# A change to a kernel

A Trainium2 kernel in Tile. Each change is traced through the code before it is run; then its result is given, and at the end why.

## The inputs

From the reference program:

~~~python
D_MODEL = 1024
BATCH = 1
SEQ = 256
DEPTH = 2
HEAD_DIM = 64
N_FOX = 6
N_DSA = 5
N_SB = 5
N_IDX_HEADS = 8
IDX_DIM = 64
TOPK_MAX = 256
N_MEM = 256
N_CA_HEADS = 4
CA_HEAD_DIM = 128
D_FF = 2816
ROPE_THETA = 10000.0
Q_BLOCK = 128
NORM_EPS = 1e-6
N_BRANCH = 3
HALF_STEP = 0.5
FGATE_BIAS_OFFSET = 3.0
FOX_W = N_FOX * HEAD_DIM
DSA_W = N_DSA * HEAD_DIM
SB_W = N_SB * HEAD_DIM
CA_W = N_CA_HEADS * CA_HEAD_DIM
IN_SPLITS = (3 * FOX_W, N_FOX, 3 * DSA_W, N_IDX_HEADS * IDX_DIM, IDX_DIM, N_IDX_HEADS, 3 * SB_W, N_BRANCH * D_MODEL)
D_IN = 3 * FOX_W + N_FOX + 3 * DSA_W + N_IDX_HEADS * IDX_DIM + IDX_DIM + N_IDX_HEADS + 3 * SB_W + N_BRANCH * D_MODEL
kernel_name = 'hybrid_fox_dsa_stickbreak_macaron_trunk'
_drawn_inputs = setup_inputs
def setup_inputs(seed: int = 0) -> dict:
    key = jax.random.key(seed)
    ks = jax.random.split(key, 24)
    f32 = jnp.float32
    def dense(k, shape):
        return jax.random.normal(k, shape, f32) * (shape[-2] ** -0.5)
    def gain(k, shape):
        return 1.0 + 0.02 * jax.random.normal(k, shape, f32)
    return {
        'x': jax.random.normal(ks[0], (BATCH, SEQ, D_MODEL), f32),
        'mem': jax.random.normal(ks[1], (BATCH, N_MEM, D_MODEL), f32),
        'positions': jnp.broadcast_to(jnp.arange(SEQ, dtype=jnp.int32), (BATCH, SEQ)),
        'ffn1_norm': gain(ks[2], (DEPTH, D_MODEL)),
        'ffn1_w_gu': dense(ks[3], (DEPTH, D_MODEL, 2 * D_FF)),
        'ffn1_w_down': dense(ks[4], (DEPTH, D_FF, D_MODEL)),
        'mix_norm': gain(ks[5], (DEPTH, D_MODEL)),
        'w_in': dense(ks[6], (DEPTH, D_MODEL, D_IN)),
        'b_fgate': FGATE_BIAS_OFFSET + 0.1 * jax.random.normal(ks[7], (DEPTH, N_FOX), f32),
        'w_fox_out': dense(ks[8], (DEPTH, FOX_W, D_MODEL)),
        'w_dsa_out': dense(ks[9], (DEPTH, DSA_W, D_MODEL)),
        'w_sb_out': dense(ks[10], (DEPTH, SB_W, D_MODEL)),
        'w_out': dense(ks[11], (DEPTH, D_MODEL, D_MODEL)),
        'ca_norm': gain(ks[12], (DEPTH, D_MODEL)),
        'mem_norm': gain(ks[13], (DEPTH, D_MODEL)),
        'ca_w_q': dense(ks[14], (DEPTH, D_MODEL, CA_W)),
        'ca_w_kv': dense(ks[15], (DEPTH, D_MODEL, 2 * CA_W)),
        'ca_w_o': dense(ks[16], (DEPTH, CA_W, D_MODEL)),
        'ffn2_norm': gain(ks[17], (DEPTH, D_MODEL)),
        'ffn2_w_gu': dense(ks[18], (DEPTH, D_MODEL, 2 * D_FF)),
        'ffn2_w_down': dense(ks[19], (DEPTH, D_FF, D_MODEL)),
        'final_norm': gain(ks[20], (D_MODEL,)),
    }
def setup_inputs(seed=0):
    import zlib
    import numpy as np
    out = dict(_drawn_inputs(seed))
    spreads = {}
    factors = {'ffn1_norm': 2.901,
     'b_fgate': 33.328,
     'ca_norm': 8.0,
     'mem_norm': 8.0,
     'ffn2_norm': 4.002,
     'final_norm': 8.746}
    for name, (base, spread) in spreads.items():
        noise = np.random.default_rng([zlib.crc32(name.encode()), seed]).standard_normal(out[name].shape)
        drawn = base * np.exp(spread * noise) if base else spread * noise
        out[name] = __import__('jax').numpy.asarray(drawn.astype(out[name].dtype))
    for name, factor in factors.items():
        out[name] = (out[name] * factor).astype(out[name].dtype)
    return out
~~~

## The kernel

This version passes the check below.

~~~python
from contextlib import ExitStack
import numpy as np
import concourse.bass as bass
import concourse.tile as tile
from concourse import mybir
from concourse._compat import with_exitstack
F32 = mybir.dt.float32
F32R = mybir.dt.float32r
I32 = mybir.dt.int32
AF = mybir.ActivationFunctionType
OP = mybir.AluOpType
AX = mybir.AxisListType
PSUM = bass.MemoryType.PSUM
L, D, S, FF, NM = 2, 1024, 256, 2816, 256
KD = D // 128
KF = FF // 128
NFOX, NDSA, NSB, NIDX, NCA = 6, 5, 5, 8, 4
FOX0, FOXF = 0, 1152
DSA0 = 1158
IQ0, IK0, IW0 = 2118, 2630, 2694
SB0 = 2702
G0 = 3662
NEG = -1.0e30
GONE = -3.0e38
EPS = 1e-6
@with_exitstack
def trunk(ctx: ExitStack, tc: tile.TileContext, x, mem, positions, ffn1_norm, ffn1_w_gu, ffn1_w_down,
          mix_norm, w_in, b_fgate, w_fox_out, w_dsa_out, w_sb_out, w_out, ca_norm, mem_norm, ca_w_q,
          ca_w_kv, ca_w_o, ffn2_norm, ffn2_w_gu, ffn2_w_down, final_norm, inv_freq, out):
    nc = tc.nc
    PE, ACT, DVE, POOL, SP = nc.tensor, nc.scalar, nc.vector, nc.gpsimd, nc.sync
    consts = ctx.enter_context(tc.tile_pool(name="consts", bufs=1))
    wts = ctx.enter_context(tc.tile_pool(name="wts", bufs=1))
    acts = ctx.enter_context(tc.tile_pool(name="acts", bufs=1))
    psum = ctx.enter_context(tc.tile_pool(name="psum", bufs=1, space=PSUM))
    def acc_ps():
        return psum.tile([128, 512], F32, name="acc", bufs=3)
    def qk_ps():
        return psum.tile([128, 512], F32, name="qk", bufs=2)
    def tr_ps():
        return psum.tile([128, 512], F32, name="tr", bufs=2)
    def o_ps():
        return psum.tile([128, 256], F32, name="ops", bufs=1)
    tabs = {"load": None, "ops": []}
    def table(name):
        with ExitStack() as es:
            for i in tabs["ops"]:
                es.enter_context(tc.issue_after(i.ins))
            tabs["load"] = ACT.preload_act_table_set(name)
        tabs["ops"] = []
    def tact(*a, **k):
        with tc.issue_after(tabs["load"].ins):
            i = ACT.activation(*a, **k)
        tabs["ops"].append(i)
    LNEXP, SILU, SIGM = "natural_log_exp_and_others", "silu_and_others", "sigmoid_and_others"
    table(LNEXP)
    share = {"pool": 0, "n": 0, "high": "ACT"}
    def groups(nk, per):
        n = -(-nk // per)
        base, r = divmod(nk, n)
        return [base + (i < r) for i in range(n)]
    def sub_split(lo, raw, h):
        share["n"] += 1
        eng = POOL if share["pool"] and share["n"] % share["pool"] == 0 else DVE
        eng.tensor_tensor(lo, raw, h.bitcast(F32), op=OP.subtract)
    def load_w(cols, first=None):
        n = sum(c.shape[1] for c in cols)
        rows = cols[0].shape[0]
        res = []
        k0 = 0
        for g in first or groups(-(-rows // 128), 2048 // n):
            full = min(g, rows // 128 - k0)
            rest = min(128, rows - (k0 + full) * 128) if full < g else 0
            raw = wts.tile([128, 2048], F32, name="wraw", bufs=3)
            rv = raw[:, :g * n].rearrange("p (k n) -> p k n", n=n)
            c0 = 0
            for c in cols:
                cs = slice(c0, c0 + c.shape[1])
                if full:
                    SP.dma_start(rv[:, :full, cs],
                                 c[k0 * 128:(k0 + full) * 128].rearrange("(k p) n -> p k n", p=128))
                if rest:
                    SP.dma_start(rv[:rest, full, cs], c[(k0 + full) * 128:])
                c0 += c.shape[1]
            k1 = 0
            for gg in groups(g, 1024 // n):
                h = wts.tile([128, 1024], F32R, name="wh", bufs=5)
                lo = wts.tile([128, 1024], F32R, name="wl", bufs=5)
                for p, a, b in ((128, k1, min(k1 + gg, full)), (rest, max(k1, full), k1 + gg)):
                    if b > a and p:
                        r = raw[:p, a * n:b * n]
                        o = slice((a - k1) * n, (b - k1) * n)
                        if share["high"] == "DVE":
                            DVE.tensor_copy(h[:p, o], r)
                        else:
                            ACT.activation(h[:p, o], r, AF.Copy)
                        sub_split(lo[:p, o], r, h[:p, o])
                for j in range(gg):
                    p = 128 if k1 + j < full else rest
                    res.append((h[:p, j * n:(j + 1) * n], lo[:p, j * n:(j + 1) * n]))
                k1 += gg
            k0 += g
        return res
    def mm3(ps, a, b, first, last):
        PE.matmul(ps, a[0], b[0], start=first, stop=False)
        PE.matmul(ps, a[0], b[1], start=False, stop=False)
        PE.matmul(ps, a[1], b[0], start=False, stop=last)
    def cols(w, s):
        return [v[:, s * 128:(s + 1) * 128] for v in w]
    def split(h, lo, src):
        ACT.activation(h, src, AF.Copy)
        DVE.tensor_tensor(lo, src, h.bitcast(F32), op=OP.subtract)
    def masked(t, fill, pattern, base, cm, cmp=OP.is_ge):
        POOL.affine_select(t, t, pattern=pattern, compare_op=cmp, fill=fill, base=base, channel_multiplier=cm)
    ones = consts.tile([128, 128], F32, name="ones")
    ident = consts.tile([128, 128], F32, name="ident")
    triones = consts.tile([128, 256], F32, name="triones")
    negu = consts.tile([128, 128], F32R, name="negu")
    negones = consts.tile([128, 128], F32R, name="negones")
    cmask = consts.tile([128, 384], F32, name="cmask")
    smask = consts.tile([128, 384], F32, name="smask")
    sel = consts.tile([128, NFOX, 128], F32R, name="sel")
    cneg = consts.tile([128, 256], F32R, name="cneg")
    gcol = consts.tile([128, 80], F32, name="gcol")
    cosf = consts.tile([128, 2, 64], F32, name="cosf")
    sinf = consts.tile([128, 2, 64], F32, name="sinf")
    bfg = consts.tile([128, L, NFOX], F32, name="bfg")
    xT = [consts.tile([128, S], F32, name=f"xT{k}") for k in range(KD)]
    xh = [consts.tile([128, S], F32R, name=f"xh{k}") for k in range(KD)]
    xl = [consts.tile([128, S], F32R, name=f"xl{k}") for k in range(KD)]
    xg = list(zip(xh, xl))
    def bcast(src, dims):
        return bass.AP(tensor=src.tensor, offset=src.offset, ap=[[0, 128]] + dims)
    def newton(r, ps, m, a, b):
        DVE.tensor_scalar(m, ps, 1.0 / D, EPS, op0=OP.mult, op1=OP.add)
        tact(a, m, AF.Ln)
        tact(b, a, AF.Exp, scale=-0.5)
        DVE.tensor_tensor(a, b, b, op=OP.mult)
        DVE.scalar_tensor_tensor(a, a, -0.5, m, op0=OP.mult, op1=OP.mult)
        DVE.scalar_tensor_tensor(r, a, 1.5, b, op0=OP.add, op1=OP.mult)
    def stats(sq):
        ps = tr_ps()
        PE.matmul(ps[:, :256], ones, sq, start=True, stop=True)
        for t in range(2):
            PE.matmul(ps[:, 256 + t:257 + t], sq[:, t * 128:(t + 1) * 128], ones[:, 0:1], start=True, stop=True)
        m = acts.tile([128, 258], F32, name="rs_m", bufs=1)
        a = acts.tile([128, 258], F32, name="rs_a", bufs=1)
        b = acts.tile([128, 258], F32, name="rs_b", bufs=1)
        r = acts.tile([128, 258], F32, name="rs_r", bufs=2)
        newton(r, ps[:, :258], m, a, b)
        return r
    sqacc = [None]
    def prep(k, src, h, lo, gi):
        scaled(k, src, h, lo, gi)
        square(k, src)
    def scaled(k, src, h, lo, gi):
        g = gcol[:, gi * 8 + k:gi * 8 + k + 1]
        ACT.activation(h, src, AF.Copy, scale=g)
        DVE.scalar_tensor_tensor(lo, src, g, h.bitcast(F32), op0=OP.mult, op1=OP.subtract)
    def square(k, src):
        sq = acts.tile([128, S], F32, name="sq", bufs=2)
        ACT.activation(sq, src, AF.Square)
        if k == 0:
            sqacc[0] = sq
        else:
            n = acts.tile([128, S], F32, name="sqa", bufs=2)
            POOL.tensor_tensor(n, sqacc[0], sq, op=OP.add)
            sqacc[0] = n
    GI = {"ffn1": 0, "mix": 2, "ca": 4, "ffn2": 6, "mem": 8}
    def rb2(r):
        return r[:, None, :256].to_broadcast([128, 2, 256])
    def transposed(src, k, bank=tr_ps):
        ps = bank()
        for j in range(2):
            for t in range(2):
                PE.transpose(ps[:, j * 256 + t * 128:j * 256 + (t + 1) * 128],
                             src[t][:, (k + j) * 128:(k + j + 1) * 128], ident)
        return ps
    POOL.memset(ident, 1.0)
    masked(ident, 0.0, [[-1, 128]], 0, 1, OP.is_equal)
    with tc.tile_pool(name="start", bufs=1) as st:
        xin = [st.tile([128, D], F32, name=f"xin{t}") for t in range(2)]
        gr = [st.tile([16 * n, 128], F32, name=f"gr{n}") for n in (1, 4)]
        for t in range(2):
            SP.dma_start(xin[t], x[0, t * 128:(t + 1) * 128, :])
        norms = (ffn1_norm, mix_norm, ca_norm, ffn2_norm, mem_norm)
        for i, nrm in enumerate(norms):
            ACT.dma_start(gr[0] if i == 0 else gr[1][(i - 1) * 16:i * 16, :],
                          nrm.rearrange("l (k p) -> (l k) p", p=128))
        ps = o_ps()
        PE.transpose(ps[:, :16], gr[0], ident[:16, :16])
        DVE.tensor_copy(gcol[:, :16], ps[:, :16])
        pss = [transposed(xin, k, (tr_ps, qk_ps)[k // 4]) for k in range(0, KD, 2)]
        xps = [p[:, j * 256:(j + 1) * 256] for p in pss for j in range(2)]
        for k in range(KD):
            scaled(k, xps[k], xh[k], xl[k], GI["ffn1"])
        for k in range(KD):
            DVE.tensor_copy(xT[k], xps[k])
            square(k, xT[k])
        ps = o_ps()
        PE.transpose(ps[:, :64], gr[1], ident[:64, :64])
        DVE.tensor_copy(gcol[:, 16:], ps[:, :64])
    POOL.memset(ones, 1.0)
    def late_constants(st):
        POOL.memset(triones, 1.0)
        masked(triones[:, :128], 0.0, [[1, 128]], 0, -1)
        POOL.memset(cmask, 0.0)
        POOL.memset(smask, 0.0)
        for c in (0, 256):
            masked(cmask[:, c:c + 128], NEG, [[-1, 128]], 0, 1)
            masked(smask[:, c:c + 128], NEG, [[1, 128]], -1, -1)
        selr = st.tile([128, NFOX, 128], F32, name="selr")
        selb = st.tile([128, NFOX, 128], F32, name="selb")
        for t, b in ((selr, 0), (selb, -32)):
            POOL.memset(t, 1.0)
            masked(t, 0.0, [[-1, NFOX], [0, 128]], b, 1, OP.is_equal)
        DVE.tensor_tensor(sel, selr, selb, op=OP.add)
        z = st.tile([128, 256], F32, name="zero")
        POOL.memset(z, 0.0)
        DVE.tensor_copy(cneg, z)
        n1 = st.tile([128, 128], F32, name="n1")
        POOL.memset(n1, -1.0)
        DVE.tensor_copy(negones, n1)
        n2 = st.tile([128, 128], F32, name="n2")
        POOL.memset(n2, -1.0)
        masked(n2, 0.0, [[-1, 128]], 0, 1)
        DVE.tensor_copy(negu, n2)
        pos = st.tile([128, 2], I32, name="pos")
        with nc.allow_non_contiguous_dma(reason="256 positions as columns"):
            POOL.dma_start(pos, positions.rearrange("o (t p) -> p (o t)", p=128))
        ifq = st.tile([128, 32], F32, name="ifq")
        POOL.dma_start(ifq, bcast(inv_freq, [[1, 32]]))
        POOL.dma_start(bfg, bcast(b_fgate, [[NFOX, L], [1, NFOX]]))
        posf = st.tile([128, 2], F32, name="posf")
        DVE.tensor_copy(posf, pos)
        ang = st.tile([128, 2, 32], F32, name="ang")
        for t in range(2):
            DVE.tensor_scalar(ang[:, t], ifq, posf[:, t:t + 1], None, op0=OP.mult)
        MAGIC = 12582912.0
        kk = st.tile([128, 2, 32], F32, name="kk")
        kh = st.tile([128, 2, 32], F32, name="kh")
        TWO_PI = 2.0 * np.pi
        DVE.tensor_scalar(kk, ang, float(np.float32(1.0 / TWO_PI)), MAGIC, op0=OP.mult, op1=OP.add)
        DVE.tensor_scalar(kk, kk, -MAGIC, None, op0=OP.add)
        DVE.tensor_scalar(kh, kk, 1.0 / 4096.0, MAGIC, op0=OP.mult, op1=OP.add)
        DVE.tensor_scalar(kh, kh, -MAGIC, 4096.0, op0=OP.add, op1=OP.mult)
        DVE.tensor_tensor(kk, kk, kh, op=OP.subtract)
        def cut(v, bits):
            u = 2.0 ** (np.floor(np.log2(v)) - bits + 1)
            return np.floor(v / u) * u
        c1 = 6.28125
        c2 = cut(TWO_PI - c1, 11)
        c3 = cut(TWO_PI - c1 - c2, 11)
        c4 = TWO_PI - c1 - c2 - c3
        for c in (c1, c2, c3, c4):
            for q in (kh, kk):
                DVE.scalar_tensor_tensor(ang, q, -float(np.float32(c)), ang, op0=OP.mult, op1=OP.add)
        PI_LO = 3.1415925
        HALF_PI = float(np.float32(np.pi / 2))
        DVE.tensor_scalar(kk, ang, HALF_PI, -float(np.float32(TWO_PI)), op0=OP.is_gt, op1=OP.mult)
        DVE.scalar_tensor_tensor(kk, ang, HALF_PI, kk, op0=OP.add, op1=OP.add)
        for dst, a in ((sinf, ang), (cosf, kk)):
            DVE.tensor_scalar(a, a, PI_LO, -PI_LO, op0=OP.min, op1=OP.max)
            tact(dst[:, :, 32:], a, AF.Sin)
        DVE.tensor_copy(cosf[:, :, :32], cosf[:, :, 32:])
        DVE.tensor_scalar(sinf[:, :, :32], sinf[:, :, 32:], -1.0, None, op0=OP.mult)
    def ffn(l, w_gu, w_down, next_gain):
        share["pool"] = 0
        first = next_gain == GI["mix"]
        r = stats(sqacc[0])
        table(SILU)
        with tc.tile_pool(name="ffn", bufs=1) as fp:
            hT = []
            for p in range(KF // 2):
                share["pool"] = 2 if first and p < 2 else 0
                wg = load_w([w_gu[l][:, p * 256:(p + 1) * 256]], (2, 2, 4) if first and p == 0 else None)
                wu = load_w([w_gu[l][:, FF + p * 256:FF + (p + 1) * 256]])
                for s in range(2):
                    ps = acc_ps()
                    for i, w in enumerate((wg, wu)):
                        for k in range(KD):
                            mm3(ps[:, i * 256:(i + 1) * 256], cols(w[k], s), xg[k], k == 0, k == KD - 1)
                    gu = fp.tile([128, 2, S], F32, name="gu", bufs=2)
                    DVE.tensor_tensor(gu, ps.rearrange("p (i n) -> p i n", i=2), rb2(r), op=OP.mult)
                    sg = fp.tile([128, S], F32, name="sg", bufs=2)
                    tact(sg, gu[:, 0], AF.Silu)
                    hm = fp.tile([128, S], F32, name="hm", bufs=2)
                    POOL.tensor_tensor(hm, sg, gu[:, 1], op=OP.mult)
                    f = 2 * p + s
                    h = fp.tile([128, S], F32R, name=f"hh{f}")
                    lo = fp.tile([128, S], F32R, name=f"hl{f}")
                    split(h, lo, hm)
                    hT.append((h, lo))
            if next_gain is None:
                return last_down(l, w_down, hT, fp)
            if first:
                late_constants(fp)
            for p in range(KD // 2):
                pss = [acc_ps() for _ in range(2)]
                k0 = 0
                for g in groups(KF, 8):
                    w = load_w([w_down[l][k0 * 128:(k0 + g) * 128, p * 256:(p + 1) * 256]])
                    for k in range(g):
                        for s in range(2):
                            mm3(pss[s][:, :256], cols(w[k], s), hT[k0 + k], k0 + k == 0, k0 + k == KF - 1)
                    k0 += g
                for s in range(2):
                    d = 2 * p + s
                    DVE.scalar_tensor_tensor(xT[d], pss[s][:, :256], 0.5, xT[d], op0=OP.mult, op1=OP.add)
                    prep(d, xT[d], xh[d], xl[d], next_gain)
    def last_down(l, w_down, hT, fp):
        table(LNEXP)
        xt = fp.tile([128, 2, D], F32, name="xtok")
        yt = fp.tile([128, 2, D], F32, name="ytok")
        gfin = fp.tile([128, D], F32, name="gfin")
        POOL.dma_start(gfin, bcast(final_norm, [[1, D]]))
        for t in range(2):
            for k in range(0, KD, 4):
                ps = tr_ps()
                for j in range(4):
                    PE.transpose(ps[:, j * 128:(j + 1) * 128], xT[k + j][:, t * 128:(t + 1) * 128], ident)
                ACT.activation(xt[:, t, k * 128:(k + 4) * 128], ps, AF.Copy)
        blocks = ((0, 512), (512, 256), (768, 256))
        ssq = fp.tile([128, 2, 3], F32, name="ssq")
        for i, (c0, n) in enumerate(blocks):
            pss = [acc_ps()[:, :n] for _ in range(2)]
            k0 = 0
            for g in groups(KF, 2048 // n):
                w = load_w([w_down[l][k0 * 128:(k0 + g) * 128, c0:c0 + n]])
                for k in range(g):
                    for t in range(2):
                        mm3(pss[t], cols(hT[k0 + k], t), w[k], k0 + k == 0, k0 + k == KF - 1)
                k0 += g
            for t in range(2):
                xs = xt[:, t, c0:c0 + n]
                DVE.scalar_tensor_tensor(xs, pss[t], 0.5, xs, op0=OP.mult, op1=OP.add)
                junk = fp.tile([128, 512], F32, name="junk", bufs=1)
                ACT.activation(junk[:, :n], xs, AF.Square, accum_out=ssq[:, t, i:i + 1])
                DVE.tensor_tensor(yt[:, t, c0:c0 + n], xs, gfin[:, c0:c0 + n], op=OP.mult)
        tt = [fp.tile([128, 2], F32, name=f"tt{i}") for i in range(5)]
        DVE.tensor_reduce(tt[0], ssq, axis=AX.X, op=OP.add)
        newton(tt[1], tt[0], tt[2], tt[3], tt[4])
        for c in range(2):
            cs = slice(c * 512, (c + 1) * 512)
            DVE.tensor_scalar(yt[:, 0, cs], yt[:, 0, cs], tt[1][:, 0:1], None, op0=OP.mult)
            ACT.activation(yt[:, 1, cs], yt[:, 1, cs], AF.Copy, scale=tt[1][:, 1:2])
            for t in range(2):
                (SP, ACT)[t].dma_start(out[0, t * 128:(t + 1) * 128, cs], yt[:, t, cs])
    Q0, Q1 = (0, 128), (128, 384)
    def mixer_cross(l):
        share["pool"] = 3
        table(LNEXP)
        r = stats(sqacc[0])
        W = w_in[l]
        with tc.tile_pool(name="mix", bufs=1) as mp:
            def t1(dt=F32):
                return mp.tile([128, S], dt, name="t1", bufs=16)
            def t2(dt=F32):
                return mp.tile([128, 2, S], dt, name="t2", bufs=12)
            def w384():
                return mp.tile([128, 384], F32, name="w384", bufs=5)
            def osplit(ps, n):
                h = mp.tile([128, S], F32R, name="osp", bufs=18)
                lo = mp.tile([128, S], F32R, name="osp", bufs=18)
                split(h[:n], lo[:n], ps[:n])
                return (h[:n], lo[:n])
            def proj_tok(c0, n, bank=acc_ps):
                w = load_w([W[:, c0:c0 + n]])
                pss = [bank() for _ in range(2)]
                for k in range(KD):
                    for t in range(2):
                        mm3(pss[t][:, :n], cols(xg[k], t), w[k], k == 0, k == KD - 1)
                return [p[:, :n] for p in pss]
            def proj_feat(cls, bank=acc_ps):
                w = load_w([W[:, a:b] for a, b in cls])
                ps = bank()
                for s in range(sum(b - a for a, b in cls) // 128):
                    for k in range(KD):
                        mm3(ps[:, s * 256:(s + 1) * 256], cols(w[k], s), xg[k], k == 0, k == KD - 1)
                return ps
            rc = [r[:, 256 + t:257 + t] for t in range(2)]
            rc8 = mp.tile([128, 2], F32, name="rc8")
            DVE.tensor_scalar(rc8, r[:, 256:258], 0.125, None, op0=OP.mult)
            def rope(ps, t, nh, scal, dst):
                v = ps.rearrange("p (h d) -> p h d", d=64)
                b = mp.tile([128, 5, 64], F32, name="rb", bufs=2)
                half = [128, nh, 32]
                DVE.scalar_tensor_tensor(dst, v, scal, cosf[:, t, None, :].to_broadcast([128, nh, 64]),
                                         op0=OP.mult, op1=OP.mult)
                DVE.scalar_tensor_tensor(b[:, :nh, :32], v[:, :, 32:], scal,
                                         sinf[:, t, None, :32].to_broadcast(half), op0=OP.mult, op1=OP.mult)
                DVE.scalar_tensor_tensor(b[:, :nh, 32:], v[:, :, :32], scal,
                                         sinf[:, t, None, 32:].to_broadcast(half), op0=OP.mult, op1=OP.mult)
                POOL.tensor_tensor(dst, dst, b[:, :nh], op=OP.add)
            def to_feat(src, n):
                res = []
                for c0 in range(0, n, 256):
                    ps = tr_ps()
                    m = min(256, n - c0)
                    ws = [min(128, m - j * 128) for j in range(-(-m // 128))]
                    for j, w in enumerate(ws):
                        for t in range(2):
                            PE.transpose(ps[:w, j * 256 + t * 128:j * 256 + (t + 1) * 128],
                                         src[t][:, c0 + j * 128:c0 + j * 128 + w], ident)
                    for j, w in enumerate(ws):
                        o = t1()
                        ACT.activation(o[:w], ps[:w, j * 256:(j + 1) * 256], AF.Copy)
                        res.append(o)
                return res
            it = [mp.tile([128, 10, 64], F32, name="it", bufs=2) for _ in range(2)]
            w8 = mp.tile([128, 2, NIDX], F32, name="w8")
            pss = proj_tok(IQ0, 320)
            for t in range(2):
                rope(pss[t], t, 5, rc[t], it[t][:, 0:5])
            pss = proj_tok(IQ0 + 320, 264, qk_ps)
            for t in range(2):
                DVE.tensor_scalar(w8[:, t], pss[t][:, 256:264], rc[t], float(np.float32(8 ** -0.5)) * 0.125,
                                  op0=OP.mult, op1=OP.mult)
                rope(pss[t][:, :256], t, 4, rc[t], it[t][:, 5:9])
                POOL.tensor_copy(it[t][:, 9], it[t][:, 8])
            iT = to_feat([v.rearrange("p h d -> p (h d)") for v in it], 640)
            sc = [mp.tile([128, c1 - c0], F32, name=f"sc{t}") for t, (c0, c1) in enumerate((Q0, Q1))]
            for h in range(NIDX):
                b = 64 * (h % 2)
                q = iT[h // 2]
                ps = qk_ps()
                PE.matmul(ps[:, 0:128], q[b:b + 64, 0:128], iT[4][b:b + 64, 0:128], start=True, stop=True)
                PE.matmul(ps[:, 128:384], q[b:b + 64, 128:256], iT[4][b:b + 64, :], start=True, stop=True)
                rl = w384()
                ACT.activation(rl, ps[:, :384], AF.Relu)
                for t, (c0, c1) in enumerate((Q0, Q1)):
                    DVE.scalar_tensor_tensor(sc[t], rl[:, c0:c1], w8[:, t, h:h + 1],
                                             cmask[:, c0:c1] if h == 0 else sc[t], op0=OP.mult, op1=OP.add)
            dmask = mp.tile([128, 384], F32, name="dmask")
            for t, (c0, c1) in enumerate((Q0, Q1)):
                for i in range(8):
                    m8 = mp.tile([128, 8], F32, name="m8", bufs=2)
                    DVE.max(m8, sc[t])
                    DVE.match_replace(sc[t], m8, sc[t], GONE)
                DVE.tensor_scalar(dmask[:, c0:c1], sc[t], -2.0e38, NEG, op0=OP.is_gt, op1=OP.mult)
            POOL.tensor_tensor(dmask, dmask, cmask, op=OP.add)
            def softmax_pv(lg, v, h, ot, b):
                nm = mp.tile([128, 2], F32, name="nm", bufs=4)
                sm = mp.tile([128, 2], F32, name="sm", bufs=4)
                p = lg
                for t, (c0, c1) in enumerate((Q0, Q1)):
                    DVE.tensor_reduce(nm[:, t:t + 1], lg[:, c0:c1], axis=AX.X, op=OP.max, negate=True)
                    tact(p[:, c0:c1], lg[:, c0:c1], AF.Exp, bias=nm[:, t:t + 1], accum_out=sm[:, t:t + 1])
                rs = mp.tile([128, 2], F32, name="rsm", bufs=4)
                DVE.reciprocal(rs, sm)
                for t, (c0, c1) in enumerate((Q0, Q1)):
                    DVE.tensor_scalar(p[:, c0:c1], p[:, c0:c1], rs[:, t:t + 1], None, op0=OP.mult)
                ps = tr_ps()
                for j in range(3):
                    PE.transpose(ps[:, j * 128:(j + 1) * 128], p[:, j * 128:(j + 1) * 128], ident)
                pT = w384()
                ACT.activation(pT, ps[:, :384], AF.Copy)
                pv(ot, b, v, h, pT[:, 0:256], pT[:, 256:384])
            def pv(ot, b, v, h, p0, p1):
                o = ot[b:b + 64, :]
                PE.matmul(o, v[0][:, h * 64:(h + 1) * 64], p0, start=True, stop=False)
                PE.matmul(o[:, 128:256], v[1][:, h * 64:(h + 1) * 64], p1, start=False, stop=True)
            def tok_v(pss, n):
                res = []
                for t in range(2):
                    v = mp.tile([128, 384], F32, name="vtok", bufs=4)
                    ACT.activation(v[:, :n], pss[t][:, :n], AF.Copy, scale=rc[t])
                    res.append(v)
                return res
            fqk = []
            for c in range(3):
                ps = proj_feat([(FOX0 + c * 256, FOX0 + (c + 1) * 256)])
                for s in range(2):
                    o = t1()
                    DVE.scalar_tensor_tensor(o, ps[:, s * 256:(s + 1) * 256], 0.125 if 2 * c + s < 3 else 1.0,
                                             r[:, :256], op0=OP.mult, op1=OP.mult)
                    fqk.append(o)
            pss = proj_tok(768, 390)
            fv = tok_v(pss, 384)
            y = mp.tile([128, 2, NFOX], F32, name="fy")
            for t in range(2):
                DVE.scalar_tensor_tensor(y[:, t], pss[t][:, 384:390], rc[t], bfg[:, l], op0=OP.mult, op1=OP.add)
            ay = mp.tile([128, 2, NFOX], F32, name="fay")
            lf = mp.tile([128, 2, NFOX], F32, name="lf")
            nlf = mp.tile([128, 2, NFOX], F32, name="nlf")
            ACT.activation(ay, y, AF.Abs)
            tact(ay, ay, AF.Exp, scale=-1.0)
            tact(ay, ay, AF.Ln, bias=1.0)
            DVE.scalar_tensor_tensor(lf, y, 0.0, ay, op0=OP.min, op1=OP.subtract)
            DVE.tensor_scalar(nlf, lf, -1.0, None, op0=OP.mult)
            ps = tr_ps()
            PE.matmul(ps[:NFOX, :256], nlf[:, 0], triones, start=True, stop=False)
            PE.matmul(ps[:NFOX, 128:256], nlf[:, 1], triones[:, :128], start=False, stop=True)
            PE.matmul(ps[:, 256:256 + NFOX], triones[:, :128], lf[:, 0], start=True, stop=True)
            PE.matmul(ps[:, 264:264 + NFOX], ones, lf[:, 0], start=True, stop=False)
            PE.matmul(ps[:, 264:264 + NFOX], triones[:, :128], lf[:, 1], start=False, stop=True)
            cq = mp.tile([128, 2, 8], F32, name="cq")
            for t in range(2):
                DVE.tensor_copy(cq[:, t, :NFOX], ps[:, 256 + 8 * t:256 + 8 * t + NFOX])
            ACT.activation(cneg[:NFOX], ps[:NFOX, :256], AF.Copy)
            DVE.tensor_tensor(cneg[32:32 + NFOX], ps[:NFOX, :256], cneg[:NFOX].bitcast(F32), op=OP.subtract)
            ofox = []
            for h in range(NFOX):
                q, k, b = fqk[h // 2], fqk[3 + h // 2], 64 * (h % 2)
                ps = qk_ps()
                PE.matmul(ps[:, 0:256], sel[:, h], cneg, start=True, stop=False)
                PE.matmul(ps[:, 0:128], q[b:b + 64, 0:128], k[b:b + 64, 0:128], start=False, stop=True)
                PE.matmul(ps[:, 256:512], sel[:, h], cneg, start=True, stop=False)
                PE.matmul(ps[:, 256:512], q[b:b + 64, 128:256], k[b:b + 64, :], start=False, stop=True)
                lg = w384()
                DVE.scalar_tensor_tensor(lg[:, 0:128], ps[:, 0:128], cq[:, 0, h:h + 1], cmask[:, 0:128],
                                         op0=OP.add, op1=OP.add)
                DVE.scalar_tensor_tensor(lg[:, 128:384], ps[:, 256:512], cq[:, 1, h:h + 1], cmask[:, 128:384],
                                         op0=OP.add, op1=OP.add)
                if b == 0:
                    ot = o_ps()
                softmax_pv(lg, fv, h, ot, b)
                if b:
                    ofox.append(osplit(ot, 128))
            dT = []
            dqk = [mp.tile([128, 10, 64], F32, name="it", bufs=2) for _ in range(2)]
            for i in range(2):
                dt = [v[:, 5 * i:5 * i + 5] for v in dqk]
                pss = proj_tok(DSA0 + 320 * i, 320)
                for t in range(2):
                    rope(pss[t], t, 5, (rc8[:, t:t + 1], rc[t])[i], dt[t])
                dT.append(to_feat([v.rearrange("p h d -> p (h d)") for v in dt], 320))
            dv = tok_v(proj_tok(DSA0 + 640, 320), 320)
            odsa = []
            for h in range(NDSA):
                q, k, b = dT[0][h // 2], dT[1][h // 2], 64 * (h % 2)
                ps = qk_ps()
                PE.matmul(ps[:, 0:128], q[b:b + 64, 0:128], k[b:b + 64, 0:128], start=True, stop=True)
                PE.matmul(ps[:, 128:384], q[b:b + 64, 128:256], k[b:b + 64, :], start=True, stop=True)
                lg = w384()
                DVE.tensor_tensor(lg, ps[:, :384], dmask, op=OP.add)
                if b == 0:
                    ot = o_ps()
                softmax_pv(lg, dv, h, ot, b)
                if b or h == NDSA - 1:
                    odsa.append(osplit(ot, 64 + b))
            gates = []
            def gate_proj(c0, c1):
                for c in range(c0, c1):
                    ps = proj_feat([(G0 + c * 256, G0 + (c + 1) * 256)])
                    g = t2()
                    DVE.tensor_tensor(g, ps.rearrange("p (i n) -> p i n", i=2), rb2(r), op=OP.mult)
                    gates.append(g)
            gate_proj(0, 5)
            sq, sk = [], []
            for i, lst in enumerate((sq, sk)):
                ps = proj_feat([(SB0 + 320 * i, SB0 + 320 * i + 256)])
                for s in range(2):
                    o = t1()
                    DVE.scalar_tensor_tensor(o, ps[:, s * 256:(s + 1) * 256], (0.125, 1.0)[i], r[:, :256],
                                             op0=OP.mult, op1=OP.mult)
                    lst.append(o)
            ps = proj_feat([(SB0 + 256, SB0 + 320), (SB0 + 576, SB0 + 640)])
            for i, lst in enumerate((sq, sk)):
                o = t1()
                DVE.scalar_tensor_tensor(o[:64], ps[64 * i:64 * i + 64, :256], (0.125, 1.0)[i],
                                         r[64 * i:64 * i + 64, :256], op0=OP.mult, op1=OP.mult)
                lst.append(o)
            sv = tok_v(proj_tok(SB0 + 640, 320), 320)
            osb = []
            for j in range(3):
                nh = 2 if j < 2 else 1
                zm = mp.tile([128, 2, 384], F32, name="zm", bufs=1)
                az = mp.tile([128, 2, 384], F32, name="az", bufs=1)
                sph = mp.tile([128, 2, 384], F32R, name="sph", bufs=1)
                spl = mp.tile([128, 2, 384], F32R, name="spl", bufs=1)
                zm, az, sph, spl = zm[:, :nh], az[:, :nh], sph[:, :nh], spl[:, :nh]
                for i in range(nh):
                    b = 64 * i
                    ps = qk_ps()
                    q, k = sq[j], sk[j]
                    PE.matmul(ps[:, 0:256], k[b:b + 64, 0:128], q[b:b + 64, :], start=True, stop=True)
                    PE.matmul(ps[:, 256:384], k[b:b + 64, 128:256], q[b:b + 64, 128:256], start=True, stop=True)
                    DVE.tensor_tensor(zm[:, i], ps[:, :384], smask, op=OP.add)
                ACT.activation(az, zm, AF.Abs)
                tact(az, az, AF.Exp, scale=-1.0)
                tact(az, az, AF.Ln, bias=1.0)
                DVE.scalar_tensor_tensor(az, zm, 0.0, az, op0=OP.max, op1=OP.add)
                split(sph, spl, az)
                ps0, ps1 = qk_ps(), qk_ps()
                p0 = ps0[:, :nh * 256].rearrange("p (h n) -> p h n", h=nh)
                p1 = ps1[:, :nh * 256].rearrange("p (h n) -> p h n", h=nh)
                for v in (sph, spl):
                    PE.matmul(p0, negu, v[:, :, 0:256], start=v is sph, stop=False)
                for v in (sph, spl):
                    PE.matmul(p0[:, :, 128:256], negones, v[:, :, 256:384], start=False, stop=v is spl)
                for v in (sph, spl):
                    PE.matmul(p1[:, :, 0:128], negu, v[:, :, 256:384], start=v is sph, stop=v is spl)
                DVE.tensor_tensor(zm[:, :, 0:256], p0, zm[:, :, 0:256], op=OP.add)
                DVE.tensor_tensor(zm[:, :, 256:384], p1[:, :, 0:128], zm[:, :, 256:384], op=OP.add)
                tact(az, zm, AF.Exp)
                ot = o_ps()
                for i in range(nh):
                    pv(ot, 64 * i, sv, 2 * j + i, az[:, i, 0:256], az[:, i, 256:384])
                osb.append(osplit(ot, 64 * nh))
            gate_proj(5, 12)
            table(SIGM)
            for g in gates:
                tact(g, g, AF.Sigmoid)
            table(LNEXP)
            mgn = []
            for k in range(0, KD, 2):
                mi = mp.tile([128, 2, 256], F32, name="mi", bufs=2)
                SP.dma_start(mi, mem[0, :, k * 128:(k + 2) * 128].rearrange("(t p) n -> p t n", p=128))
                ps = transposed([mi[:, t] for t in range(2)], 0)
                for j in range(2):
                    mgn.append((t1(F32R), t1(F32R)))
                    prep(k + j, ps[:, j * 256:(j + 1) * 256], mgn[-1][0], mgn[-1][1], GI["mem"] + l)
            rm = stats(sqacc[0])
            merged = []
            share["high"] = "DVE"
            for br, (wo, ot) in enumerate(((w_fox_out, ofox), (w_dsa_out, odsa), (w_sb_out, osb))):
                for cc in range(2):
                    w = load_w([wo[l][:, cc * 512:(cc + 1) * 512]])
                    for c in (2 * cc, 2 * cc + 1):
                        ps = acc_ps()
                        for s in range(2):
                            for k in range(3):
                                mm3(ps[:, s * 256:(s + 1) * 256], cols(w[k], 2 * (c % 2) + s), ot[k], k == 0, k == 2)
                        g = gates[br * 4 + c]
                        DVE.tensor_tensor(g, ps.rearrange("p (i n) -> p i n", i=2), g, op=OP.mult)
                        if br:
                            POOL.tensor_tensor(g, gates[br * 4 + c - 4], g, op=OP.add)
            for c in range(4):
                merged.append(t2(F32R))
            for c in range(4):
                lo = t2(F32R)
                split(merged[c], lo, gates[8 + c])
                merged[c] = (merged[c], lo)
            mg = [tuple(v[:, j] for v in merged[c]) for c in range(4) for j in range(2)]
            share["high"] = "ACT"
            scale = 128 ** -0.5
            def ca_proj(Wc, c0, rhs, rr):
                res = []
                for c in range(2):
                    w = load_w([Wc[:, c0 + c * 256:c0 + (c + 1) * 256]])
                    ps = acc_ps()
                    for s in range(2):
                        for k in range(KD):
                            mm3(ps[:, s * 256:(s + 1) * 256], cols(w[k], s), rhs[k], k == 0, k == KD - 1)
                    o = t2()
                    DVE.tensor_tensor(o, ps.rearrange("p (i n) -> p i n", i=2), rb2(rr), op=OP.mult)
                    res += [o[:, 0], o[:, 1]]
                return res
            kT = ca_proj(ca_w_kv[l], 0, mgn, rm)
            for c in range(4):
                w = load_w([w_out[l][:, c * 256:(c + 1) * 256]])
                for s in range(2):
                    ps = acc_ps()
                    d = 2 * c + s
                    for k in range(KD):
                        mm3(ps[:, :256], cols(w[k], s), mg[k], k == 0, k == KD - 1)
                    DVE.tensor_tensor(xT[d], ps[:, :256], xT[d], op=OP.add)
                    prep(d, xT[d], xh[d], xl[d], GI["ca"] + l)
            qT = ca_proj(ca_w_q[l], 0, xg, stats(sqacc[0]))
            w = load_w([ca_w_kv[l][:, 512:1024]])
            pss = [acc_ps() for _ in range(2)]
            for k in range(KD):
                for t in range(2):
                    mm3(pss[t], cols(mgn[k], t), w[k], k == 0, k == KD - 1)
            vm = []
            for t in range(2):
                v = mp.tile([128, 2, 256], F32, name="mi", bufs=2)
                ACT.activation(v.rearrange("p a b -> p (a b)"), pss[t], AF.Copy, scale=rm[:, 256 + t:257 + t])
                vm.append(v.rearrange("p a b -> p (a b)"))
            oc = []
            with tc.high_priority(offset=400):
                for h in range(NCA):
                    ps = qk_ps()
                    for t in range(2):
                        PE.matmul(ps[:, t * 256:(t + 1) * 256], qT[h][:, t * 128:(t + 1) * 128], kT[h],
                                  start=True, stop=True)
                    nm = mp.tile([128, 2], F32, name="nm", bufs=4)
                    sm = mp.tile([128, 2], F32, name="sm", bufs=4)
                    p = t2()
                    DVE.tensor_reduce(nm, ps.rearrange("p (t n) -> p t n", t=2), axis=AX.X, op=OP.max)
                    DVE.tensor_scalar(nm, nm, -scale, None, op0=OP.mult)
                    for t in range(2):
                        tact(p[:, t], ps[:, t * 256:(t + 1) * 256], AF.Exp, bias=nm[:, t:t + 1],
                             scale=scale, accum_out=sm[:, t:t + 1])
                    DVE.reciprocal(sm, sm)
                    for t in range(2):
                        DVE.tensor_scalar(p[:, t], p[:, t], sm[:, t:t + 1], None, op0=OP.mult)
                    ps = tr_ps()
                    for kt in range(2):
                        for t in range(2):
                            PE.transpose(ps[:, kt * 256 + t * 128:kt * 256 + (t + 1) * 128],
                                         p[:, t, kt * 128:(kt + 1) * 128], ident)
                    pT = t2()
                    ACT.activation(pT, ps.rearrange("p (k n) -> p k n", k=2), AF.Copy)
                    ot = o_ps()
                    for kt in range(2):
                        PE.matmul(ot, vm[kt][:, h * 128:(h + 1) * 128], pT[:, kt], start=kt == 0, stop=kt == 1)
                    oc.append(osplit(ot, 128))
            for c in range(4):
                w = load_w([ca_w_o[l][:, c * 256:(c + 1) * 256]])
                for s in range(2):
                    ps = acc_ps()
                    d = 2 * c + s
                    for k in range(NCA):
                        mm3(ps[:, :256], cols(w[k], s), oc[k], k == 0, k == NCA - 1)
                    DVE.tensor_tensor(xT[d], ps[:, :256], xT[d], op=OP.add)
                    prep(d, xT[d], xh[d], xl[d], GI["ffn2"] + l)
    for l in range(L):
        ffn(l, ffn1_w_gu, ffn1_w_down, GI["mix"] + l)
        mixer_cross(l)
        ffn(l, ffn2_w_gu, ffn2_w_down, GI["ffn1"] + 1 if l + 1 < L else None)
_INS = ['x', 'mem', 'positions', 'ffn1_norm', 'ffn1_w_gu', 'ffn1_w_down', 'mix_norm', 'w_in', 'b_fgate',
        'w_fox_out', 'w_dsa_out', 'w_sb_out', 'w_out', 'ca_norm', 'mem_norm', 'ca_w_q', 'ca_w_kv', 'ca_w_o',
        'ffn2_norm', 'ffn2_w_gu', 'ffn2_w_down', 'final_norm']
_OUTS = [((1, 256, 1024), 'float32')]
def kernel(**inputs):
    import concourse.bacc as _bacc
    from concourse.bass_utils import run_bass_kernel_spmd as _run
    nc = _bacc.Bacc("TRN2", target_bir_lowering=False, num_devices=1)
    arrays, args = {}, []
    def put(name, a):
        arrays[f"in_{name}_dram"] = a
        args.append(nc.dram_tensor(f"in_{name}_dram", a.shape, mybir.dt.from_np(a.dtype), kind="ExternalInput").ap())
    for name in _INS:
        put(name, np.ascontiguousarray(inputs[name]))
    put("inv_freq", (10000.0 ** (-np.arange(32) / 32.0)).astype(np.float32))
    for i, (shape, dtype) in enumerate(_OUTS):
        args.append(nc.dram_tensor(f"out_{i}_dram", shape, mybir.dt.from_np(np.dtype(dtype)),
                                   kind="ExternalOutput").ap())
    with tile.TileContext(nc, schedule_with_timeline_sim=True) as tc:
        trunk(tc, *args)
    r = _run(nc, [arrays], core_ids=[0])
    return r.results[0]["out_0_dram"]
~~~

## The check

Each version is built for the chip and then run in the instruction-level simulator with its race detector on. The run must end, and the outputs must be finite and agree with the reference within bounds. A version can fail by a data race, a semaphore race, a deadlock, NaN or inf, wrong values, a read of memory that it has not written, or a refusal by the build. The simulator fills memory that was never written with NaN and refuses most reads of bytes that still belong to an earlier tile. Tile gives a tile its slot at its first write; tiles of one tag take their slots in the order in which the code first writes them, while other ready work may be reordered; a deadlock over slots is found when the kernel is built.

## Change 1, to the kernel above

~~~diff
--- before.py
+++ after.py
@@ -40,7 +40,7 @@
     def tr_ps():
         return psum.tile([128, 512], F32, name="tr", bufs=2)
     def o_ps():
-        return psum.tile([128, 256], F32, name="ops", bufs=1)
+        return psum.tile([128, 512], F32, name="ops", bufs=1)
     tabs = {"load": None, "ops": []}
     def table(name):
         with ExitStack() as es:
@@ -143,6 +143,8 @@
         PE.matmul(ps[:, :256], ones, sq, start=True, stop=True)
         for t in range(2):
             PE.matmul(ps[:, 256 + t:257 + t], sq[:, t * 128:(t + 1) * 128], ones[:, 0:1], start=True, stop=True)
+        return rinv(ps)
+    def rinv(ps):
         m = acts.tile([128, 258], F32, name="rs_m", bufs=1)
         a = acts.tile([128, 258], F32, name="rs_a", bufs=1)
         b = acts.tile([128, 258], F32, name="rs_b", bufs=1)
@@ -176,31 +178,36 @@
                 PE.transpose(ps[:, j * 256 + t * 128:j * 256 + (t + 1) * 128],
                              src[t][:, (k + j) * 128:(k + j + 1) * 128], ident)
         return ps
+    POOL.memset(ones, 1.0)
     POOL.memset(ident, 1.0)
     masked(ident, 0.0, [[-1, 128]], 0, 1, OP.is_equal)
     with tc.tile_pool(name="start", bufs=1) as st:
         xin = [st.tile([128, D], F32, name=f"xin{t}") for t in range(2)]
-        gr = [st.tile([16 * n, 128], F32, name=f"gr{n}") for n in (1, 4)]
+        gr = [st.tile([16, 128], F32, name="gr1"), acts.tile([128, S], F32, name="sq", bufs=2)[:64, :128]]
         for t in range(2):
             SP.dma_start(xin[t], x[0, t * 128:(t + 1) * 128, :])
         norms = (ffn1_norm, mix_norm, ca_norm, ffn2_norm, mem_norm)
         for i, nrm in enumerate(norms):
             ACT.dma_start(gr[0] if i == 0 else gr[1][(i - 1) * 16:i * 16, :],
                           nrm.rearrange("l (k p) -> (l k) p", p=128))
+        ssq = st.tile([128, 2], F32, name="ssq")
+        junk = st.tile([128, D], F32, name="junk")
+        for t in range(2):
+            ACT.activation(junk, xin[t], AF.Square, accum_out=ssq[:, t:t + 1])
         ps = o_ps()
         PE.transpose(ps[:, :16], gr[0], ident[:16, :16])
         DVE.tensor_copy(gcol[:, :16], ps[:, :16])
         pss = [transposed(xin, k, (tr_ps, qk_ps)[k // 4]) for k in range(0, KD, 2)]
         xps = [p[:, j * 256:(j + 1) * 256] for p in pss for j in range(2)]
+        ps = o_ps()
+        for t in range(2):
+            PE.matmul(ps[:, t * 128:(t + 1) * 128], ssq[:, t:t + 1].to_broadcast([128, 128]), ident,
+                      start=True, stop=True)
+            PE.matmul(ps[:, 256 + t:257 + t], ident, ssq[:, t:t + 1], start=True, stop=True)
         for k in range(KD):
             scaled(k, xps[k], xh[k], xl[k], GI["ffn1"])
-        for k in range(KD):
-            DVE.tensor_copy(xT[k], xps[k])
-            square(k, xT[k])
-        ps = o_ps()
-        PE.transpose(ps[:, :64], gr[1], ident[:64, :64])
-        DVE.tensor_copy(gcol[:, 16:], ps[:, :64])
-    POOL.memset(ones, 1.0)
+        ssps = ps
+        gains = gr[1]
     def late_constants(st):
         POOL.memset(triones, 1.0)
         masked(triones[:, :128], 0.0, [[1, 128]], 0, -1)
@@ -267,12 +274,16 @@
     def ffn(l, w_gu, w_down, next_gain):
         share["pool"] = 0
         first = next_gain == GI["mix"]
-        r = stats(sqacc[0])
-        table(SILU)
+        r = None if first else stats(sqacc[0])
+        if r is not None:
+            table(SILU)
         with tc.tile_pool(name="ffn", bufs=1) as fp:
             hT = []
             for p in range(KF // 2):
-                share["pool"] = 2 if first and p < 2 else 0
+                share["pool"] = 0 if first and p < 2 else 0
+                if first and p == 2:
+                    for k in range(KD):
+                        DVE.tensor_copy(xT[k], xps[k])
                 wg = load_w([w_gu[l][:, p * 256:(p + 1) * 256]], (2, 2, 4) if first and p == 0 else None)
                 wu = load_w([w_gu[l][:, FF + p * 256:FF + (p + 1) * 256]])
                 for s in range(2):
@@ -280,6 +291,12 @@
                     for i, w in enumerate((wg, wu)):
                         for k in range(KD):
                             mm3(ps[:, i * 256:(i + 1) * 256], cols(w[k], s), xg[k], k == 0, k == KD - 1)
+                    if r is None:
+                        r = rinv(ssps)
+                        table(SILU)
+                        gps = o_ps()
+                        PE.transpose(gps[:, :64], gains, ident[:64, :64])
+                        DVE.tensor_copy(gcol[:, 16:], gps[:, :64])
                     gu = fp.tile([128, 2, S], F32, name="gu", bufs=2)
                     DVE.tensor_tensor(gu, ps.rearrange("p (i n) -> p i n", i=2), rb2(r), op=OP.mult)
                     sg = fp.tile([128, S], F32, name="sg", bufs=2)
@@ -513,7 +530,7 @@
                 DVE.scalar_tensor_tensor(lg[:, 128:384], ps[:, 256:512], cq[:, 1, h:h + 1], cmask[:, 128:384],
                                          op0=OP.add, op1=OP.add)
                 if b == 0:
-                    ot = o_ps()
+                    ot = o_ps()[:, :256]
                 softmax_pv(lg, fv, h, ot, b)
                 if b:
                     ofox.append(osplit(ot, 128))
@@ -535,7 +552,7 @@
                 lg = w384()
                 DVE.tensor_tensor(lg, ps[:, :384], dmask, op=OP.add)
                 if b == 0:
-                    ot = o_ps()
+                    ot = o_ps()[:, :256]
                 softmax_pv(lg, dv, h, ot, b)
                 if b or h == NDSA - 1:
                     odsa.append(osplit(ot, 64 + b))
@@ -594,7 +611,7 @@
                 DVE.tensor_tensor(zm[:, :, 0:256], p0, zm[:, :, 0:256], op=OP.add)
                 DVE.tensor_tensor(zm[:, :, 256:384], p1[:, :, 0:128], zm[:, :, 256:384], op=OP.add)
                 tact(az, zm, AF.Exp)
-                ot = o_ps()
+                ot = o_ps()[:, :256]
                 for i in range(nh):
                     pv(ot, 64 * i, sv, 2 * j + i, az[:, i, 0:256], az[:, i, 256:384])
                 osb.append(osplit(ot, 64 * nh))
@@ -693,7 +710,7 @@
                                          p[:, t, kt * 128:(kt + 1) * 128], ident)
                     pT = t2()
                     ACT.activation(pT, ps.rearrange("p (k n) -> p k n", k=2), AF.Copy)
-                    ot = o_ps()
+                    ot = o_ps()[:, :256]
                     for kt in range(2):
                         PE.matmul(ot, vm[kt][:, h * 128:(h + 1) * 128], pT[:, kt], start=kt == 0, stop=kt == 1)
                     oc.append(osplit(ot, 128))
~~~

### Trace

1. Diff, hunk by hunk.
 - `o_ps` goes from `[128, 256]` to `[128, 512]` F32, tag `ops`, one buffer.
 - `stats` is cut in two; `rinv(ps)` takes the `rs_*` tiles and `newton`.
 - `POOL.memset(ones, 1.0)` moves ahead of `ident`.
 - `gr[1]` becomes a `[:64, :128]` view of an `acts` tile of tag `sq`.
 - New `ssq` `[128, 2]` and `junk` `[128, D]` in `start`, with two ACT Square reductions.
 - A second `o_ps()` receives four matmuls. The `xT` copies, `square` calls and second gain transpose leave the start block; `ssps` and `gains` are bound.
 - `ffn`: `r` is `None` when `first`; `table(SILU)` moves; `share["pool"]` is always 0; `xT` copies come at `p == 2`; `rinv`, the SILU load and the gain transpose come after the first `mm3` group.
 - Four `ot = o_ps()` become `o_ps()[:, :256]`.

2. Does the wider `ops` tile overrun PSUM? 512 × 4 = 2048 bytes is one bank, and the old 1024-byte tile was already padded to one. The total is `acc` 3 + `qk` 2 + `tr` 2 + `ops` 1 = 8 banks, all that exist.

3. Do any `o_ps` users meet the wrong width? `pv` writes `o = ot[b:b + 64, :]` with a 256-column `p0`; `osplit` copies `ps[:n]` into `[128, 256]` tiles. The fox, dsa, sb and cross sites all take `[:, :256]`. The remaining uses, in the start block and `gps`, slice explicitly.

4. Is the new sum of squares the same quantity? `ACT.activation(junk, xin[t], AF.Square, accum_out=ssq[:, t:t + 1])` sums 1024 features of token t·128+p on partition p. The matmul computes lhsT.T @ rhs; with lhsT[k,m] = ssq[k] for all m and rhs the identity, out[m,n] = ssq[n]. Column t·128+n therefore holds that token's sum on every partition, which is what `ones` against `sqacc[0]` gave. Columns 256 and 257 are ident.T @ ssq[:, t], the token-wise form. `newton` still applies 1/D and EPS. The values agree up to rounding.

5. Are those operands legal? K = 128 and M = 128, N = 128 or 1, F32 throughout, output in one bank at partition 0. The broadcast stationary has free step 0, with partitions still from dim 0; the Trainium skill's SBUF page makes later dims plain element steps along the partition. The TensorE page's column-step range concerns fast weight load, which FP32 does not use. `to_broadcast` on a sliced tile is already used by `rb2`. No printed rule refuses a zero step, though the builder's own check is not visible.

6. Four `start=True` matmuls share a bank: does one damage another? By the Trainium skill's PSUM page, `first_mm` clears written bits, not data. Each matmul is a complete group on disjoint columns (0–127, 256, 128–255, 257), so nothing later accumulates onto cleared bits. `newton` reads `ps[:, :258]`, columns 0–257, all written.

7. Does the single `ops` slot lock up? The first `ps` is written by the `gr[0]` transpose and read by the `gcol[:, :16]` copy. The second, `ssps`, takes the slot after that copy. The third, `gps`, is first written after `rinv(ssps)` in code order; it waits for DVE's first `tensor_scalar` of `newton`, which needs only the four matmuls. Those need `ssq`, `ident` and the slot. No edge goes back to `gps`. The next user is the fox `ot`, after `gcol[:, 16:]` has been copied.

8. Do the `tr` and `qk` tiles behind `xps` survive to `p == 2`? k = 0, 2 use `tr`, k = 4, 6 use `qk`, so all four banks are held. In the first `ffn`, p = 0 and p = 1 take only `acc_ps()` and one `o_ps()`. `stats` is skipped because `r = None if first`. At p = 2 eight DVE copies read `xps`. The next `tr` or `qk` request is in `mixer_cross`, via `stats`. Nothing requests those slots earlier, so no circular wait forms.

9. Is `xT` read before it is written? The first reader is `DVE.scalar_tensor_tensor(xT[d], pss[s][:, :256], 0.5, xT[d]...)` in the down loop, after all 11 trips of p (0 to 10). The trip p = 2 is always reached. `xh` and `xl` still come from `xps` through `scaled`, with `gcol[:, :8]` written above.

10. `sqacc[0]` starts as `None` with the start `square` calls gone. `ffn` for l = 0 has `next_gain` 2, so `first` is true and it is not read. The down loop's `prep(0, ...)` takes the `k == 0` arm and sets it; the mixer's `stats(sqacc[0])` follows. Other calls carry 1, 3 and None, never 2.

11. Could `gains` lose its `sq` slot? It is the first `sq` tile of two. Four DMAs fill rows 0–15, 16–31, 32–47, 48–63, all 64 rows and 128 columns that the transpose reads. The next `sq` tiles come from `prep` at d = 0 and d = 1; the latter reuses slot 0 and comes after the transpose, whose read Tile orders against it. `acts` outlives `start`, so closing that pool does not free it.

12. Is `gcol[:, 16:]` in time? Its first reader is `prep` with gi = 2, columns 16–23, in the down loop. The copy at p = 0, s = 0 precedes it, and Tile tracks the read.

13. `ssq` and `junk` live in `start`, closed before `ffn` opens its pool. The readers of `ssq` are PE matmuls issued inside the block, so releases depend on them. `start` grows by about 4 KiB for `junk` and loses a 512-byte tile; it is far smaller than the `ffn` pool's 44 KiB of `hh`/`hl` alone, which later takes that space.

14. Activation tables: `newton`'s Ln and Exp run through `tact` after the LNEXP load, and `table(SILU)` is issued after those ops. The first Silu comes later in the same trip. Square and Copy were already used plainly under LNEXP. For other `ffn` calls the load stands where it stood.

15. Moved `ones`: it is a constant with no earlier reader; the POOL queue merely does it first. With `share["pool"]` at 0, `sub_split` picks DVE, a legal engine for the same operands. The weight tiles per trip are unchanged: 3 + 2 = 5 `wh` slots at p = 0.

16. Weighing: no fault was found. The riskiest new access is the late read of `xps` at p = 2 from banks held across the pool's end; it is closed by `r = None if first else stats(sqacc[0])`, which keeps `tr` unrequested. A residual doubt is the builder's view of a zero-step stationary. The forecast is that the version passes.

Verdict before the run: it passes the check (chance of passing: 87 in 100).

### Result

The version passed the check.

## Why change 1 passed

A near version deadlocked:

~~~text
DeadlockException: Deadlock detected!
Tile acc_430 (needed by I-431, InstMatmult from kernel.py::105) is waiting for a slot of tag 'acc' (without tag= or offset=, a tile's tag is its name) of pool 'psum' (bufs=3); all of that tag's slots are held by acc_233, acc_292, acc_371.
Tile tr_187 (needed by I-188, InstMatmult from kernel.py::144) is waiting for a slot of tag 'tr' (without tag= or offset=, a tile's tag is its name) of pool 'psum' (bufs=2); all of that tag's slots are held by tr_125, tr_130.
[cut]
~~~

From that version to this one (the hunks that bear on the fault; 11 others are left out):

~~~diff
--- before.py
+++ after.py
@@ -139,5 +138,5 @@
         DVE.tensor_tensor(a, b, b, op=OP.mult)
         DVE.scalar_tensor_tensor(a, a, -0.5, m, op0=OP.mult, op1=OP.mult)
-        last["r"] = DVE.scalar_tensor_tensor(r, a, 1.5, b, op0=OP.add, op1=OP.mult)
+        DVE.scalar_tensor_tensor(r, a, 1.5, b, op0=OP.add, op1=OP.mult)
     def stats(sq):
         ps = tr_ps()
@@ -145,4 +144,6 @@
         for t in range(2):
             PE.matmul(ps[:, 256 + t:257 + t], sq[:, t * 128:(t + 1) * 128], ones[:, 0:1], start=True, stop=True)
+        return rinv(ps)
+    def rinv(ps):
         m = acts.tile([128, 258], F32, name="rs_m", bufs=1)
         a = acts.tile([128, 258], F32, name="rs_a", bufs=1)
@@ -197,11 +200,13 @@
         pss = [transposed(xin, k, (tr_ps, qk_ps)[k // 4]) for k in range(0, KD, 2)]
         xps = [p[:, j * 256:(j + 1) * 256] for p in pss for j in range(2)]
+        ps = o_ps()
+        for t in range(2):
+            PE.matmul(ps[:, t * 128:(t + 1) * 128], ssq[:, t:t + 1].to_broadcast([128, 128]), ident,
+                      start=True, stop=True)
+            PE.matmul(ps[:, 256 + t:257 + t], ident, ssq[:, t:t + 1], start=True, stop=True)
         for k in range(KD):
             scaled(k, xps[k], xh[k], xl[k], GI["ffn1"])
-        for k in range(KD):
-            last["sq"] = square(k, xps[k], xT[k])
-        ps = o_ps()
-        PE.transpose(ps[:, :64], gr[1], ident[:64, :64])
-        DVE.tensor_copy(gcol[:, 16:], ps[:, :64])
+        ssps = ps
+        gains = gr[1]
     def late_constants(st):
         POOL.memset(triones, 1.0)
@@ -270,15 +275,14 @@
         share["pool"] = 0
         first = next_gain == GI["mix"]
-        r = stats(sqacc[0])
-        r_last = last["r"]
-        table(SILU)
+        r = None if first else stats(sqacc[0])
+        if r is not None:
+            table(SILU)
         with tc.tile_pool(name="ffn", bufs=1) as fp:
             hT = []
             for p in range(KF // 2):
-                share["pool"] = 4 if first and p < 3 else 0
+                share["pool"] = 0 if first and p < 2 else 0
                 if first and p == 2:
-                    with tc.issue_after(r_last.ins):
-                        for k in range(KD):
-                            DVE.tensor_copy(xT[k], xps[k])
+                    for k in range(KD):
+                        DVE.tensor_copy(xT[k], xps[k])
                 wg = load_w([w_gu[l][:, p * 256:(p + 1) * 256]], (2, 2, 4) if first and p == 0 else None)
                 wu = load_w([w_gu[l][:, FF + p * 256:FF + (p + 1) * 256]])
@@ -288,4 +292,10 @@
                         for k in range(KD):
                             mm3(ps[:, i * 256:(i + 1) * 256], cols(w[k], s), xg[k], k == 0, k == KD - 1)
+                    if r is None:
+                        r = rinv(ssps)
+                        table(SILU)
+                        gps = o_ps()
+                        PE.transpose(gps[:, :64], gains, ident[:64, :64])
+                        DVE.tensor_copy(gcol[:, 16:], gps[:, :64])
                     gu = fp.tile([128, 2, S], F32, name="gu", bufs=2)
                     DVE.tensor_tensor(gu, ps.rearrange("p (i n) -> p i n", i=2), rb2(r), op=OP.mult)
~~~

The place most likely to break was the four `tr` and `qk` banks behind `xps`. The DVE copies at `p == 2` read them and release them there.

In the near version, `ffn` began with `r = stats(sqacc[0])`, whose `tr_ps()` is a third `tr` tile. The message shows it: `tr_187` waits while `tr_125` and `tr_130`, likely the start block's transposes, hold both slots. Their last readers, the `xT` copies, stood inside `tc.issue_after(r_last.ins)`, so they had to follow the end of `newton`, which needs `tr_187`. That closes a cycle.

The `acc` line is likely a consequence. `acc_233`, `acc_292` and `acc_371` are released by `gu` multiplies that need `r`, so `acc_430`, the fourth group, finds none of three slots free.

Here `r = None if first else stats(sqacc[0])` asks for no `tr` tile in the first `ffn`. `rinv(ssps)` takes the statistics from an `ops` bank filled from `ssq`, and the copies carry no edge to `r`. The earlier kernel copied `xps` inside the start block, before `stats`.

The rule, that a tile waits until a slot of its tag is released, comes from the message together with the code.

The trace in hindsight. Step 8 decided it: the first `ffn` takes "only `acc_ps()` and one `o_ps()`" before the copies, and step 16 named the line that prevents the near version's cycle. Recounted: 2 + 2 banks under `xps`, 8 PSUM banks in all, 3 + 2 = 5 `wh` tiles at `p = 0`, 44 KiB of `hh`/`hl`, next gains 2, 1, 3 and None. Step 11's "the latter reuses slot 0" guesses which slot the allocator picks; ordering does not depend on it. Step 5 left open whether the builder takes a zero-step stationary; the result settles that for builder and simulator, while its behaviour on a chip is not run.

To carry over. When the reads of PSUM tiles are postponed past later work, list every request for the same tag in between and check whether the postponed reads are ordered behind a result that needs such a request.
